# PEER expert loop: per-column GELU handshake, with the weighted diagonal built on the Vector engine

A Trainium2 kernel in raw Bass, reviewed for correctness before it was run.

## The reference

~~~python
import math, functools
import jax, jax.numpy as jnp
from jax import lax
import numpy as np
D_MODEL = 1024
BATCH = 1
SEQ = 256
DEPTH = 2
DEC_BATCH = 1
DEC_SEQ = 32
PAST_LEN = 512
CHUNK = 64
N_EVEN = (DEPTH + 1) // 2
N_ODD = DEPTH // 2
EPS = 1e-6
CONV_W = 4
A_HEADS = 4
A_DK = 128
A_DV = 128
A_WIDTH = A_HEADS * A_DV
B_WIDTH = 512
B_BLOCKS = 8
B_BLOCK = B_WIDTH // B_BLOCKS
RG_C = 8.0
AB_IN = 4 * A_WIDTH + 2 * A_HEADS + 2 * B_WIDTH
AB_SPLITS = [3 * A_WIDTH, 4 * A_WIDTH, 4 * A_WIDTH + A_HEADS, 4 * A_WIDTH + 2 * A_HEADS,
             4 * A_WIDTH + 2 * A_HEADS + B_WIDTH]
C_HEADS = 8
C_DH = 64
C_VD = 2 * C_DH
C_WIDTH = C_HEADS * C_VD
Q_BLOCK = 128
PEER_HEADS = 8
N_KEYS = 128
N_EXPERTS = N_KEYS * N_KEYS
PEER_TOPK = 16
PEER_DQ = 256
PEER_BLOCK = 256
kernel_name = 'hybrid_gdn_rglru_diffattn_peer_stream_step'
def rmsnorm(x, g):
    x32 = x.astype(jnp.float32)
    y = x32 * lax.rsqrt(jnp.mean(x32 * x32, axis=-1, keepdims=True) + EPS)
    return (y * g.astype(jnp.float32)).astype(x.dtype)
def l2norm(x):
    x32 = x.astype(jnp.float32)
    return x32 * lax.rsqrt(jnp.sum(x32 * x32, axis=-1, keepdims=True) + EPS)
def causal_conv(x, prev, w):
    t = x.shape[1]
    xp = jnp.concatenate([prev.astype(x.dtype), x], axis=1)
    out = sum(xp[:, j:j + t] * w[j] for j in range(CONV_W))
    return out, xp[:, -(CONV_W - 1):]
def gated_delta_rule(q, k, v, g, beta, s0, chunk):
    f32 = jnp.float32
    bsz, t, nh, _ = q.shape
    dv = v.shape[-1]
    n = t // chunk
    def to_chunks(a):
        a = a.astype(f32).reshape((bsz, n, chunk, nh) + a.shape[3:])
        return jnp.moveaxis(a, (1, 3), (0, 2))
    q, k, v, g, beta = (to_chunks(a) for a in (q, k, v, g, beta))
    gc = jnp.cumsum(g, axis=-1)
    pos = jnp.arange(chunk)
    lower = pos[:, None] >= pos[None, :]
    decay = jnp.exp(jnp.where(lower, gc[..., :, None] - gc[..., None, :], -jnp.inf))
    kb = k * beta[..., None]
    a_strict = jnp.where(pos[:, None] > pos[None, :],
                         jnp.einsum('nbhid,nbhjd->nbhij', kb, k) * decay, 0.0)
    lhs = a_strict + jnp.eye(chunk, dtype=f32)
    solve = functools.partial(lax.linalg.triangular_solve, left_side=True, lower=True)
    u = solve(lhs, v * beta[..., None])
    w = solve(lhs, kb * jnp.exp(gc)[..., None])
    qk = jnp.einsum('nbhid,nbhjd->nbhij', q, k) * decay
    def step(s, xs):
        q_c, k_c, u_c, w_c, gc_c, qk_c = xs
        v_new = u_c - jnp.einsum('bhck,bhkv->bhcv', w_c, s)
        o_c = (jnp.einsum('bhck,bhkv->bhcv', q_c * jnp.exp(gc_c)[..., None], s)
               + jnp.einsum('bhij,bhjv->bhiv', qk_c, v_new))
        g_last = gc_c[..., -1:]
        s = (s * jnp.exp(g_last)[..., None]
             + jnp.einsum('bhck,bhcv->bhkv', k_c * jnp.exp(g_last - gc_c)[..., None], v_new))
        return s, o_c
    s_fin, o = lax.scan(step, s0.astype(f32), (q, k, u, w, gc, qk))
    o = jnp.moveaxis(o, (0, 2), (1, 3)).reshape(bsz, t, nh, dv)
    return o, s_fin
def lru_combine(c1, c2):
    a1, b1 = c1
    a2, b2 = c2
    return a1 * a2, a2 * b1 + b2
def mixer_ab(h, conv_a_prev, s0, conv_b_prev, h0, w_in, w_out, a_conv_w, a_log, a_dt_bias,
             a_norm, b_conv_w, b_conv_b, b_ga_w, b_ga_b, b_gx_w, b_gx_b, b_lambda, chunk):
    f32 = jnp.float32
    bsz, t, _ = h.shape
    qkv, z, beta_l, alpha_l, xb, gb = jnp.split(h @ w_in, AB_SPLITS, axis=-1)
    qkv, conv_a_new = causal_conv(qkv, conv_a_prev, a_conv_w)
    q, k, v = jnp.split(jax.nn.silu(qkv), 3, axis=-1)
    q = l2norm(q.reshape(bsz, t, A_HEADS, A_DK)) * A_DK ** -0.5
    k = l2norm(k.reshape(bsz, t, A_HEADS, A_DK))
    v = v.reshape(bsz, t, A_HEADS, A_DV)
    beta = jax.nn.sigmoid(beta_l.astype(f32))
    g = -jnp.exp(a_log.astype(f32)) * jax.nn.softplus(alpha_l.astype(f32) + a_dt_bias.astype(f32))
    o, s_new = gated_delta_rule(q, k, v, g, beta, s0, chunk)
    o = rmsnorm(o, a_norm).astype(h.dtype) * jax.nn.silu(z.reshape(bsz, t, A_HEADS, A_DV))
    xc, conv_b_new = causal_conv(xb, conv_b_prev, b_conv_w)
    xc = xc + b_conv_b
    xblk = xc.reshape(bsz, t, B_BLOCKS, B_BLOCK)
    r = jax.nn.sigmoid(jnp.einsum('btni,nij->btnj', xblk, b_ga_w).reshape(bsz, t, B_WIDTH) + b_ga_b)
    i = jax.nn.sigmoid(jnp.einsum('btni,nij->btnj', xblk, b_gx_w).reshape(bsz, t, B_WIDTH) + b_gx_b)
    log_a = -RG_C * r.astype(f32) * jax.nn.softplus(-b_lambda.astype(f32))
    a = jnp.exp(log_a)
    u = jnp.sqrt(-jnp.expm1(2.0 * log_a)) * (i * xc).astype(f32)
    u = u.at[:, 0].add(a[:, 0] * h0.astype(f32))
    _, hs = lax.associative_scan(lru_combine, (a, u), axis=1)
    ob = hs.astype(h.dtype) * jax.nn.gelu(gb)
    out = jnp.concatenate([o.reshape(bsz, t, A_WIDTH), ob], axis=-1) @ w_out
    return out, conv_a_new, s_new.astype(h.dtype), conv_b_new, hs[:, -1].astype(h.dtype)
def diff_attn_block(q, k, v, q_pos, k_pos, lam, lam_init, norm_g):
    s = jnp.einsum('bqhcd,bkhcd->bhcqk', q.astype(jnp.float32), k.astype(jnp.float32)) * C_DH ** -0.5
    mask = (k_pos[None, :] // CHUNK) <= (q_pos[:, None] // CHUNK)
    p = jax.nn.softmax(jnp.where(mask, s, -jnp.inf), axis=-1)
    p = p[:, :, 0] - lam * p[:, :, 1]
    o = jnp.einsum('bhqk,bkhe->bqhe', p, v.astype(jnp.float32))
    return rmsnorm(o, norm_g) * (1.0 - lam_init)
def mixer_c(h, k_past, v_past, q_pos, k_pos, w_qkv, w_out, lq1, lk1, lq2, lk2, norm_g, lam_init):
    f32 = jnp.float32
    bsz, t, _ = h.shape
    q, k, v = jnp.split(h @ w_qkv, 3, axis=-1)
    q = q.reshape(bsz, t, C_HEADS, 2, C_DH)
    k = k.reshape(bsz, t, C_HEADS, 2, C_DH)
    v = v.reshape(bsz, t, C_HEADS, C_VD)
    lam = (jnp.exp(jnp.sum(lq1.astype(f32) * lk1.astype(f32)))
           - jnp.exp(jnp.sum(lq2.astype(f32) * lk2.astype(f32))) + lam_init)
    if k_past is None:
        outs = []
        for qs in range(0, t, Q_BLOCK):
            qe = min(qs + Q_BLOCK, t)
            outs.append(diff_attn_block(q[:, qs:qe], k[:, :qe], v[:, :qe], q_pos[qs:qe], k_pos[:qe],
                                        lam, lam_init, norm_g))
        o = jnp.concatenate(outs, axis=1)
    else:
        k_all = jnp.concatenate([k_past.astype(h.dtype), k], axis=1)
        v_all = jnp.concatenate([v_past.astype(h.dtype), v], axis=1)
        o = diff_attn_block(q, k_all, v_all, q_pos, k_pos, lam, lam_init, norm_g)
    out = o.reshape(bsz, t, C_WIDTH).astype(h.dtype) @ w_out
    return out, k, v
def peer(h, w_query, sub_keys, u_emb, v_emb):
    f32 = jnp.float32
    bsz, t, d = h.shape
    n_tok = bsz * t
    pad = (-n_tok) % PEER_BLOCK
    hb = jnp.pad(h.reshape(n_tok, d), ((0, pad), (0, 0))).reshape(-1, PEER_BLOCK, d)
    def block(xb):
        qry = (xb @ w_query).astype(f32).reshape(PEER_BLOCK, PEER_HEADS, 2, PEER_DQ // 2)
        sc = jnp.einsum('thpd,pnd->thpn', qry, sub_keys.astype(f32))
        s1, i1 = lax.top_k(sc[:, :, 0], PEER_TOPK)
        s2, i2 = lax.top_k(sc[:, :, 1], PEER_TOPK)
        cand_s = (s1[..., :, None] + s2[..., None, :]).reshape(PEER_BLOCK, PEER_HEADS, PEER_TOPK * PEER_TOPK)
        cand_i = (i1[..., :, None] * N_KEYS + i2[..., None, :]).reshape(PEER_BLOCK, PEER_HEADS, PEER_TOPK * PEER_TOPK)
        top_s, sel = lax.top_k(cand_s, PEER_TOPK)
        idx = jnp.take_along_axis(cand_i, sel, axis=-1)
        gate = jax.nn.softmax(top_s, axis=-1)
        act = jax.nn.gelu(jnp.einsum('thed,td->the', u_emb[idx], xb).astype(f32))
        return jnp.einsum('the,thed->td', (gate * act).astype(xb.dtype), v_emb[idx])
    return lax.map(block, hb).reshape(-1, d)[:n_tok].reshape(bsz, t, d)
def trunk(x, st_a_conv, st_a_delta, st_b_conv, st_b_h, c_k, c_v, p, past):
    t = x.shape[1]
    chunk = min(CHUNK, t)
    q_pos = past + jnp.arange(t)
    k_pos = jnp.arange(past + t)
    a_conv, a_delta, b_conv, b_h, new_k, new_v = [], [], [], [], [], []
    for l in range(DEPTH):
        j = l // 2
        h = rmsnorm(x, p['norm_mix'][l])
        if l % 2 == 0:
            out, ca, sd, cb, hb = mixer_ab(
                h, st_a_conv[j], st_a_delta[j], st_b_conv[j], st_b_h[j],
                p['ab_w_in'][j], p['ab_w_out'][j], p['a_conv_w'][j], p['a_log'][j], p['a_dt_bias'][j],
                p['a_norm'][j], p['b_conv_w'][j], p['b_conv_b'][j], p['b_gate_a_w'][j], p['b_gate_a_b'][j],
                p['b_gate_x_w'][j], p['b_gate_x_b'][j], p['b_lambda'][j], chunk)
            a_conv.append(ca)
            a_delta.append(sd)
            b_conv.append(cb)
            b_h.append(hb)
        else:
            lam_init = 0.8 - 0.6 * math.exp(-0.3 * l)
            out, kn, vn = mixer_c(
                h, None if c_k is None else c_k[j], None if c_v is None else c_v[j], q_pos, k_pos,
                p['c_w_qkv'][j], p['c_w_out'][j], p['c_lambda_q1'][j], p['c_lambda_k1'][j],
                p['c_lambda_q2'][j], p['c_lambda_k2'][j], p['c_norm'][j], lam_init)
            new_k.append(kn)
            new_v.append(vn)
        x = x + out
        x = x + peer(rmsnorm(x, p['norm_ffn'][l]), p['peer_w_query'][l], p['peer_sub_keys'][l],
                     p['peer_u'][l], p['peer_v'][l])
    y = rmsnorm(x, p['norm_final'])
    return (y, jnp.stack(a_conv), jnp.stack(a_delta), jnp.stack(b_conv), jnp.stack(b_h),
            jnp.stack(new_k), jnp.stack(new_v))
def setup_inputs(seed: int = 0) -> dict:
    key = jax.random.key(seed)
    ks = jax.random.split(key, 40)
    f32 = jnp.float32
    d = D_MODEL
    def nrm(i, shape, scale):
        return jax.random.normal(ks[i], shape, f32) * scale
    def gain(i, shape):
        return 1.0 + 0.02 * jax.random.normal(ks[i], shape, f32)
    a_log = jnp.log(jax.random.uniform(ks[9], (N_EVEN, A_HEADS), f32, 1.0, 16.0))
    dt = jnp.exp(jax.random.uniform(ks[10], (N_EVEN, A_HEADS), f32, math.log(1e-3), math.log(1e-1)))
    a_dt_bias = dt + jnp.log(-jnp.expm1(-dt))
    ar = jax.random.uniform(ks[18], (N_EVEN, B_WIDTH), f32, 0.9, 0.999) ** (1.0 / RG_C)
    b_lambda = jnp.log(ar) - jnp.log1p(-ar)
    return {
        'x_prompt': nrm(0, (BATCH, SEQ, d), 1.0),
        'x_sample': nrm(1, (DEC_BATCH, DEC_SEQ, d), 1.0),
        'state_a_conv': nrm(2, (N_EVEN, DEC_BATCH, CONV_W - 1, 3 * A_WIDTH), 1.0),
        'state_a_delta': nrm(3, (N_EVEN, DEC_BATCH, A_HEADS, A_DK, A_DV), 0.1),
        'state_b_conv': nrm(4, (N_EVEN, DEC_BATCH, CONV_W - 1, B_WIDTH), 1.0),
        'state_b_rglru': nrm(5, (N_EVEN, DEC_BATCH, B_WIDTH), 0.5),
        'cache_c_k': nrm(6, (N_ODD, DEC_BATCH, PAST_LEN, C_HEADS, 2, C_DH), 1.0),
        'cache_c_v': nrm(7, (N_ODD, DEC_BATCH, PAST_LEN, C_HEADS, C_VD), 1.0),
        'norm_mix': gain(8, (DEPTH, d)),
        'norm_ffn': gain(11, (DEPTH, d)),
        'norm_final': gain(12, (d,)),
        'ab_w_in': nrm(13, (N_EVEN, d, AB_IN), d ** -0.5),
        'ab_w_out': nrm(14, (N_EVEN, A_WIDTH + B_WIDTH, d), (A_WIDTH + B_WIDTH) ** -0.5),
        'a_conv_w': nrm(15, (N_EVEN, CONV_W, 3 * A_WIDTH), CONV_W ** -0.5),
        'a_log': a_log,
        'a_dt_bias': a_dt_bias,
        'a_norm': gain(16, (N_EVEN, A_DV)),
        'b_conv_w': nrm(17, (N_EVEN, CONV_W, B_WIDTH), CONV_W ** -0.5),
        'b_conv_b': nrm(19, (N_EVEN, B_WIDTH), 0.02),
        'b_gate_a_w': nrm(20, (N_EVEN, B_BLOCKS, B_BLOCK, B_BLOCK), B_BLOCK ** -0.5),
        'b_gate_a_b': nrm(21, (N_EVEN, B_WIDTH), 0.02),
        'b_gate_x_w': nrm(22, (N_EVEN, B_BLOCKS, B_BLOCK, B_BLOCK), B_BLOCK ** -0.5),
        'b_gate_x_b': nrm(23, (N_EVEN, B_WIDTH), 0.02),
        'b_lambda': b_lambda,
        'c_w_qkv': nrm(24, (N_ODD, d, 3 * C_WIDTH), d ** -0.5),
        'c_w_out': nrm(25, (N_ODD, C_WIDTH, d), C_WIDTH ** -0.5),
        'c_lambda_q1': nrm(26, (N_ODD, C_DH), 0.1),
        'c_lambda_k1': nrm(27, (N_ODD, C_DH), 0.1),
        'c_lambda_q2': nrm(28, (N_ODD, C_DH), 0.1),
        'c_lambda_k2': nrm(29, (N_ODD, C_DH), 0.1),
        'c_norm': gain(30, (N_ODD, C_VD)),
        'peer_w_query': nrm(31, (DEPTH, d, PEER_HEADS * PEER_DQ), d ** -0.5),
        'peer_sub_keys': nrm(32, (DEPTH, 2, N_KEYS, PEER_DQ // 2), (PEER_DQ // 2) ** -0.5),
        'peer_u': nrm(33, (DEPTH, N_EXPERTS, d), d ** -0.5),
        'peer_v': nrm(34, (DEPTH, N_EXPERTS, d), PEER_HEADS ** -0.5),
    }
def reference(x_prompt, x_sample, state_a_conv, state_a_delta, state_b_conv, state_b_rglru,
              cache_c_k, cache_c_v, norm_mix, norm_ffn, norm_final, ab_w_in, ab_w_out, a_conv_w,
              a_log, a_dt_bias, a_norm, b_conv_w, b_conv_b, b_gate_a_w, b_gate_a_b, b_gate_x_w,
              b_gate_x_b, b_lambda, c_w_qkv, c_w_out, c_lambda_q1, c_lambda_k1, c_lambda_q2,
              c_lambda_k2, c_norm, peer_w_query, peer_sub_keys, peer_u, peer_v):
    p = dict(norm_mix=norm_mix, norm_ffn=norm_ffn, norm_final=norm_final, ab_w_in=ab_w_in,
             ab_w_out=ab_w_out, a_conv_w=a_conv_w, a_log=a_log, a_dt_bias=a_dt_bias, a_norm=a_norm,
             b_conv_w=b_conv_w, b_conv_b=b_conv_b, b_gate_a_w=b_gate_a_w, b_gate_a_b=b_gate_a_b,
             b_gate_x_w=b_gate_x_w, b_gate_x_b=b_gate_x_b, b_lambda=b_lambda, c_w_qkv=c_w_qkv,
             c_w_out=c_w_out, c_lambda_q1=c_lambda_q1, c_lambda_k1=c_lambda_k1,
             c_lambda_q2=c_lambda_q2, c_lambda_k2=c_lambda_k2, c_norm=c_norm,
             peer_w_query=peer_w_query, peer_sub_keys=peer_sub_keys, peer_u=peer_u, peer_v=peer_v)
    bp = x_prompt.shape[0]
    dt = x_prompt.dtype
    z_a_conv = jnp.zeros((N_EVEN, bp, CONV_W - 1, 3 * A_WIDTH), dt)
    z_a_delta = jnp.zeros((N_EVEN, bp, A_HEADS, A_DK, A_DV), dt)
    z_b_conv = jnp.zeros((N_EVEN, bp, CONV_W - 1, B_WIDTH), dt)
    z_b_h = jnp.zeros((N_EVEN, bp, B_WIDTH), dt)
    (y_prompt, pa_conv, pa_delta, pb_conv, pb_h, pc_k, pc_v) = trunk(
        x_prompt, z_a_conv, z_a_delta, z_b_conv, z_b_h, None, None, p, 0)
    (y_sample, sa_conv, sa_delta, sb_conv, sb_h, sc_k, sc_v) = trunk(
        x_sample, state_a_conv, state_a_delta, state_b_conv, state_b_rglru, cache_c_k, cache_c_v,
        p, cache_c_k.shape[2])
    return (y_prompt, y_sample, pa_conv, pa_delta, pb_conv, pb_h, pc_k, pc_v,
            sa_conv, sa_delta, sb_conv, sb_h, sc_k, sc_v)
_drawn_inputs = setup_inputs
def setup_inputs(seed=0):
    import zlib
    import numpy as np
    out = dict(_drawn_inputs(seed))
    spreads = {}
    factors = {'norm_final': 8.328, 'b_gate_a_b': 11.561, 'b_gate_x_b': 3.495, 'c_norm': 8.74}
    for name, (base, spread) in spreads.items():
        noise = np.random.default_rng([zlib.crc32(name.encode()), seed]).standard_normal(out[name].shape)
        drawn = base * np.exp(spread * noise) if base else spread * noise
        out[name] = __import__('jax').numpy.asarray(drawn.astype(out[name].dtype))
    for name, factor in factors.items():
        out[name] = (out[name] * factor).astype(out[name].dtype)
    return out
~~~

## The kernel before

This version passed the check below.

Parts that the change does not touch are left out, as marked.

~~~python
import math
from contextlib import ExitStack
D = 1024
KT = D // 128
NP = 256
NS = 32
NT = NP + NS
H = 4
HC = 8
PAST = 512
EPS = 1e-6
TOPK = 16
NKEY = 128
PH = 8
WSLOTS = 4
UVS = 8
NEG = -1e30
B_IN, B_OUT0, B_Q0 = 0, 24, 32
B_QKV, B_OUT1, B_Q1 = 48, 72, 80
NBLK = 96
ARENA = 30700
C_CW, C_CB, C_AL, C_DT, C_LM, C_GA, C_GX, C_AN, C_CN, C_H0, NCOL = 0, 64, 68, 77, 86, 90, 94, 98, 99, 100, 104
TILES = {0: (0, 1, 2), 1: (0, 1, 2), 2: (2, 0, 1), 3: (0, 1, 2), 4: (2, 0, 1)}
LAM_INIT = 0.8 - 0.6 * math.exp(-0.3)
def build(nc, T, DEBUG=False):
    import concourse.bass as bass
    from concourse import mybir
    F, U = mybir.dt.float32, mybir.dt.uint32
    ALU, ACT, AX = mybir.AluOpType, mybir.ActivationFunctionType, mybir.AxisListType
    with ExitStack() as ctx:
        def sb(name, shape, dt=F):
            return ctx.enter_context(nc.sbuf_tensor("sb_" + name, shape, dt))
        sems = {}
        def S(name):
            if name not in sems:
                sems[name] = ctx.enter_context(nc.semaphore(name))
# ... lines 37 to 48 left out
        X = sb("X", [128, 3, D])
        Hn = sb("Hn", [128, 3, D])
        hT = sb("hT", [128, KT, 384])
        W = sb("W", [128, WSLOTS, KT * 128])
        gB = sb("gB", [128, D])
        cols = sb("cols", [128, NCOL])
        keysT = sb("keysT", [128, 2, 2, NKEY])
        ident = sb("ident", [128, 128])
        ones = sb("ones", [128, 128])
        bm16 = sb("bm16", [128, 128])
        bm32 = sb("bm32", [128, 128])
        bm64 = sb("bm64", [128, 128])
        mhalf = sb("mhalf", [128, 18])
        ss = sb("ss", [128, 18])
        rstd = sb("rstd", [128, 18])
        mixT = sb("mixT", [128, 8, 384])
        AR = sb("AR", [128, ARENA])
        PS = ctx.enter_context(nc.psum_tensor("PS", [128, 8, 512], F))
# ... lines 67 to 84 left out
        PJ = a(16, 294)
        CV = a(16, 291)
        QK = a(8, 291)
        RN = a(8, 291)
        QU, KU, VU = a(9, 128), a(9, 128), a(9, 128)
        Dm, DT, E = a(9, 128), a(9, 128), a(9, 128)
        KBE, KDEC, BV = a(9, 128), a(9, 128), a(9, 128)
        SZ = a(4, NT)
        GG = a(4, NT)
        S0, S1, S2 = a(4, 128), a(4, 128), a(4, 128)
        GW = a(2, 4, 128)
# ... lines 96 to 100 left out
        WBA = a(8, 8)
# ... lines 102 to 104 left out
        MX = mixT[:, :, :].rearrange("p a b -> p (a b)")
# ... lines 106 to 110 left out
        TD, TS, XM, NW = (b(9, 128) for _ in range(4))
        P2, P2T, P4, P4T, P8T = TD, TS, P1, P1T, TD
        VN = Dm
        VNm = TS[:, 0:4, :]
        ON = Am
        LR = Hn[:, :, :].rearrange("p a b -> p (a b)")
# ... lines 117 to 119 left out
        L3 = HTf[:, 0:4 * 291].rearrange("p (a b) -> p a b", b=291)
        L4 = HTf[:, 4 * 291:8 * 291].rearrange("p (a b) -> p a b", b=291)
        a = Arena()
        QZ = a(8 * 2, NT)
        KTt = a(8, NT)
        Vt = a(3, D)
        KC = a(8, PAST)
        VC = a(4, D)
        PP = a(2, 2 * 384)
        PC = a(2, 384)
        PTt = a(2, 384)
        OS = a(18, 128)
        lq = a(4, 64)
        la_ = a(64)
        msk = a(384)
        assert a.at <= ARENA
        b = Arena(16 * NT + 8 * NT + 3 * D + 8 * PAST + 4 * D)
        PPs = b(2, 544)
        b2 = Arena(b.at)
        PCs = b2(1, 544)
        a = Arena()
        UV = a(UVS, 2 * D)
        SC = a(2 * 16, NKEY)
        SCS = a(4, NKEY)
        QT = a(4, NT)
        assert a.at <= ARENA
        p = Arena(UVS * 2 * D)
        cand = p(8 * 16, 16)
        p = Arena(UVS * 2 * D + 36 * NKEY + 4 * NT)
        tm = p(2, NKEY)
        V1 = p(36, 16)
        IX = p(36, 16, dt=U)
        assert p.at <= ARENA, p.at
        idx = sb("idx", [128, 288], U)
        idst = sb("idst", [128, 16], U)
        gate = sb("gate", [128, 288])
        iota16 = sb("iota16", [128, 16])
        dots = sb("dots", [128, 8])
        gl = sb("gl", [128, 8])
        wt = sb("wt", [128, 8])
        DG = sb("DG", [128, UVS, 128])
        ZR = sb("ZR", [128, 512])
        RP = sb("RP", [128, 128])
        T2 = sb("T2", [128, 8 * 16 + 8 * 16 + 8 * 16 + 8 * 16 + 64])
        topv = T2[:, 0:128]
        sel = T2[:, 128:256].bitcast(U)
        ab = T2[:, 256:384].bitcast(U)
        i1f = T2[:, 384:512]
        gsum = T2[:, 512:520]
        BA = sm[:, 0:24]
        AL, TH, MN, EX, SR, SQ_, PL, SP = (sm[:, 24 + 13 * i:24 + 13 * (i + 1)] for i in range(8))
        BE, GC, NGC, EGC, BEG, DEC, EAL, G9 = (sm[:, 130 + 9 * i:139 + 9 * i] for i in range(8))
        EGL = sm[:, 204:213]
        CLM = sm[:, 214:218]
        HB = sm[:, 218:226]
        egls = sm[:, 226:230]
        hlast = sm[:, 232:240]
        def blkw(s, k):
            return W[:, s, 128 * k:128 * k + 128]
        def unit(v, u):
            return v[:, u, :]
        BT = [(0, 4), (4, 8), (8, 9)]
        INV = ["a2", "n2", "n4", "n8", "x1", "m1", "x2", "m2", "x3", "m3"]
        INV_A = {"a2": 1, "n2": 1, "n4": 1, "n8": 0, "x1": 1, "m1": 0, "x2": 1, "m2": 0, "x3": 1, "m3": 0}
        INV_V = {"a2": 1, "n2": 1, "n4": 1, "n8": 1, "x1": 0, "m1": 1, "x2": 0, "m2": 1, "x3": 0, "m3": 1}
        def inv_count(has, st, bt):
            n = 0
            for i, name in enumerate(INV):
                for t in range(3):
                    n += has[name]
                    if i == st and t == bt:
                        return n
        block = ctx.enter_context(nc.Block())
        @block.sync
        def _(eng):
            d = nc.sync.dma_start
            for t in range(3):
                d(X[:, t, :], T["x"][:, t, :]).then_inc(S(f"x_in{t}"), 16)
            d(gB[:, :], T["gains"][0:1, :].to_broadcast([128, D])).then_inc(S("gain"), 16)
            for s in range(WSLOTS):
                d(W[:, s, :], T["w"][s]).then_inc(S(f"w_in{s}"), 16)
            def stream(b0, b1):
                with eng.Fori(0, (b1 - b0) // WSLOTS) as i:
                    for s in range(WSLOTS):
                        eng.wait_ge(S("blk"), i * WSLOTS + (b0 + s + 1 - WSLOTS))
                        d(W[:, s, :], T["w"][bass.ds(i * WSLOTS + (b0 + s), 1), :, :]
                          .rearrange("a p n -> (a p) n")).then_inc(S(f"w_in{s}"), 16)
            stream(WSLOTS, B_OUT0)
            eng.wait_ge(S("cso"), 2)
            d(T["o_conv"], CSo.rearrange("p a b -> p (a b)")).then_inc(S("out"), 16)
            stream(B_OUT0, B_Q0 + WSLOTS)
            eng.wait_ge(S("Hn"), 3)
            d(gB[:, :], T["gains"][1:2, :].to_broadcast([128, D])).then_inc(S("gain"), 16)
            eng.wait_ge(S("sfin"), 2)
# ... lines 214 to 217 left out
            stream(B_Q0 + WSLOTS, B_QKV + WSLOTS)
            eng.wait_ge(S("Hn"), 6)
            d(gB[:, :], T["gains"][2:3, :].to_broadcast([128, D])).then_inc(S("gain"), 16)
            eng.wait_ge(S("x_new"), 6)
# ... lines 222 to 224 left out
            stream(B_QKV + WSLOTS, B_OUT1 + WSLOTS)
            eng.wait_ge(S("Hn"), 9)
            d(gB[:, :], T["gains"][3:4, :].to_broadcast([128, D])).then_inc(S("gain"), 16)
            eng.wait_ge(S("ev1"), 16)
# ... lines 229 to 231 left out
            stream(B_OUT1 + WSLOTS, NBLK)
            eng.wait_ge(S("Hn"), 12)
            d(gB[:, :], T["gains"][4:5, :].to_broadcast([128, D])).then_inc(S("gain"), 16)
            for i, t in enumerate(TILES[4]):
                eng.wait_ge(S("Hn"), 12 + i + 1)
                d(T["o_y"][:, t, :], Hn[:, t, :]).then_inc(S("out"), 16)
            if DEBUG:
                d(T["dbg"], X[:, :, :]).then_inc(S("out"), 16)
            eng.wait_ge(S("out"), 16 * (9 + DEBUG))
        @block.gpsimd
        def _(eng):
            g = nc.gpsimd
            ch = Chain(eng, "pool_own")
            for m, v in ((ident, 0.0), (ones, 1.0), (bm16, 1.0), (bm32, 1.0), (bm64, 1.0), (mhalf, -0.5), (ZR, 0.0)):
                ch.add(g.memset(m[:, :], v))
            ch.add(g.memset(RP[:, :], 0.0))
# ... lines 248 to 250 left out
            ch.add(g.memset(PJ[:, :, 0:3], 0.0))
            ch.add(g.iota(iota16[:, :], pattern=[[1, 16]], base=0, channel_multiplier=0,
                          allow_small_or_imprecise_dtypes=True))
            ch.settle()
            ch.add(g.affine_select(out=ident[:, :], in_=ident[:, :], compare_op=ALU.not_equal, fill=1.0,
                                   base=0, pattern=[[-1, 128]], channel_multiplier=1))
            for r in range(-3, 4):
                ch.link(g.affine_select(out=RP[:, :], in_=RP[:, :], compare_op=ALU.not_equal, fill=1.0,
                                        base=32 * r, pattern=[[-1, 128]], channel_multiplier=1))
            for m, n in ((bm16, 16), (bm32, 32), (bm64, 64)):
                v = m[:, :].rearrange("p (a b) -> p a b", b=n)
                ch.link(g.affine_select(out=v, in_=v, compare_op=ALU.is_ge, fill=0.0, base=0,
                                        pattern=[[-n, 128 // n], [0, n]], channel_multiplier=1))
                ch.add(g.affine_select(out=v, in_=v, compare_op=ALU.is_ge, fill=0.0, base=n - 1,
                                       pattern=[[n, 128 // n], [0, n]], channel_multiplier=-1))
            ch.add(g.affine_select(out=LTp, in_=LTp, compare_op=ALU.is_ge, fill=0.0, base=0,
                                   pattern=[[1, 128]], channel_multiplier=-1))
            ch.add(g.affine_select(out=MDT, in_=MDT, compare_op=ALU.is_ge, fill=NEG, base=0,
                                   pattern=[[1, 128]], channel_multiplier=-1))
            ch.add(g.affine_select(out=MDs, in_=MDs, compare_op=ALU.is_ge, fill=NEG, base=-1,
                                   pattern=[[-1, 128]], channel_multiplier=1))
            ch.settle()
# ... lines 273 to 340 left out
            def peer(l):
                def gather(cols_, half, refill):
# ... lines 343 to 345 left out
                    for s in range(UVS):
# ... lines 347 to 349 left out
                        g.indirect_dma_start(UV[:, s, :], None, T[f"uv{l}"], bass.IndirectOffsetOnAxis(
                            ap=idst[:, 8 * half + s:8 * half + s + 1], axis=0)).then_inc(S(f"uv_in{s}"), 16)
                for un, (c0, n) in enumerate(((256, 2), (0, 8), (128, 8))):
                    eng.wait_ge(S("idx"), 3 * l + un + 1)
# ... lines 354 to 377 left out
        def _(eng):
# ... lines 379 to 401 left out
            def evac_hT(n):
                for i, t in enumerate(TILES[n]):
                    eng.wait_ge(S("tr"), 3 * n + i + 1)
                    s.activation(hT[:, 0:4, 128 * t:128 * t + 128],
                                 PS[:, 2 * t, :].rearrange("p (a b) -> p a b", b=128), ACT.Copy).then_inc(S("hT_a"), 1)
            squares(0)
            eng.wait_ge(par, 16 * 6)
# ... lines 409 to 418 left out
            for bb in range(24):
                eng.wait_ge(S("blk"), bb + 1)
                bank = PS[:, bb % 4, :]
                if bb < 12 or 16 <= bb < 20:
                    f = bb if bb < 12 else bb - 4
                    ch.add(s.activation(PJ[:, f, 3:259], bank[:, 0:NP], ACT.Copy))
                    s.activation(PJ[:, f, 262:294], bank[:, NP:NT], ACT.Copy).then_inc(S("ev0"), 1)
                elif bb < 16:
                    s.activation(SZ[:, bb - 12, :], bank[:, 0:NT], ACT.Silu).then_inc(S("ev0"), 1)
                else:
                    s.activation(GG[:, bb - 20, :], bank[:, 0:NT], ACT.Gelu_apprx_tanh).then_inc(S("ev0"), 1)
                if 2 <= bb < 14:
                    post_conv(bb - 2)
                if bb in (16, 17):
                    for i in range(4 * (bb - 16), 4 * (bb - 16) + 4):
                        eng.wait_ge(S("l2"), i + 1)
                        sc = 128.0 if i < 4 else 1.0
                        s.activation(RN[:, i, :], PS[:, 4 + i % 4, 0:291], ACT.Sqrt, bias=sc * EPS, scale=sc)\
                            .then_inc(S("l2_sqrt"), 1)
            eng.wait_ge(S("ba"), 1)
            ch.add(s.activation(TH[:, 0:9], BE, ACT.Tanh, scale=0.5))
            ch.add(s.activation(EAL, cols[:, C_AL:C_AL + 9], ACT.Exp))
            s.activation(EX, MN, ACT.Exp).then_inc(S("ba_exp"), 1)
            for i in range(8):
# ... lines 443 to 445 left out
                o = (L1, L2)[gt]
                s.activation(o[:, f, :], PS[:, 4 + i % 2, 0:291], ACT.Tanh, scale=0.5,
                             bias=HB[:, i:i + 1]).then_inc(S("gate_th"), 1)
            eng.wait_ge(S("log_a"), 4)
# ... lines 450 to 462 left out
            eng.wait_ge(S("lru_q"), 1)
            s.activation(L4, L4, ACT.Sqrt, scale=-0.5).then_inc(S("lru_sq"), 1)
            for bt, (u0, u1) in enumerate(BT):
                n = u1 - u0
                eng.wait_ge(S("at_mm"), bt + 1)
                s.activation(AT_[:, u0:u1, :], PS[:, (1, 4, 7)[bt], 0:128 * n].rearrange("p (a b) -> p a b", b=128),
                             ACT.Copy).then_inc(S("at"), 1)
            for bt, (u0, u1) in enumerate(BT):
                eng.wait_ge(S("kv_tr"), bt + 1)
                eng.wait_ge(S("aq"), 3)
                kb, vb = ((0, 2), (3, 5), (6, 6))[bt]
                for u in range(u0, u1):
                    c = 128 * (u - u0)
                    cv = c if bt < 2 else 128
                    ch.add(s.activation(KBE[:, u, :], PS[:, kb, c:c + 128], ACT.Copy, scale=BEG[:, u:u + 1]))
                    s.activation(BV[:, u, :], PS[:, vb, cv:cv + 128], ACT.Copy, scale=BE[:, u:u + 1])\
                        .then_inc(S("kbe"), 1)
            for st, name in enumerate(INV):
                for bt, (u0, u1) in enumerate(BT):
# ... lines 482 to 486 left out
                    def cp(dst, i):
                        return s.activation(dst[:, u0:u1, :], PS[:, bk + i, 0:128 * n]
                                            .rearrange("p (a b) -> p a b", b=128), ACT.Copy)
                    if name == "a2":
                        cp(P2, 0).then_inc(S("inv_a"), 1)
# ... lines 492 to 494 left out
                    elif name == "n4":
                        cp(P8T, 2).then_inc(S("inv_a"), 1)
                    else:
                        cp(XM, 0).then_inc(S("inv_a"), 1)
            for bt, (u0, u1) in enumerate(BT):
                n = u1 - u0
                eng.wait_ge(S("w_mm"), bt + 1)
                s.activation(NW[:, u0:u1, :], PS[:, (0, 4, 1)[bt], 0:128 * n].rearrange("p (a b) -> p a b", b=128),
                             ACT.Copy, scale=-1.0).then_inc(S("nw"), 1)
            for bt, bk in ((0, 2), (2, 3), (1, 5)):
                u0, u1 = BT[bt]
                n = u1 - u0
                eng.wait_ge(S("vn_mm"), (0, 2, 1)[bt] + 1)
                if bt == 2:
                    for h in range(4):
                        s.activation(VNm[:, h, :], PS[:, bk, 0:128], ACT.Copy, scale=bm32[:, 32 * h:32 * h + 1])
                s.activation(VN[:, u0:u1, :], PS[:, bk, 0:128 * n].rearrange("p (a b) -> p a b", b=128),
                             ACT.Copy).then_inc(S("vn"), 1)
            for bt, (u0, u1) in enumerate(BT):
                eng.wait_ge(S("o_mm"), (1, 3, 2)[bt])
                for u in range(u0, u1):
                    s.activation(TD[:, u, :], PS[:, (6, 1, 7)[bt], 128 * (u - u0):128 * (u - u0) + 128], ACT.Square,
                                 accum_out=ss[:, u:u + 1]).then_inc(S("o_ss"), 1)
            squares(1)
            evac_hT(1)
            def peer(l):
                def score(j):
                    eng.wait_ge(S("sc_mm"), 16 * l + j + 1)
                    bk = PS[:, j % 4, :]
                    h, pt = j // 2, j % 2
                    q = 32 * (h % 4)
                    ch.add(s.activation(SC.rearrange("p (t m) n -> p t m n", t=2)[:, :, j, :],
                                 bk[:, 0:256].rearrange("p (t n) -> p t n", t=2), ACT.Copy))
                    s.activation(SCS[q:q + 32, 2 * (h // 4) + pt, :], bk[q:q + 32, 256:384], ACT.Copy)\
                        .then_inc(S("sc"), 1)
                bq = (B_Q0, B_Q1)[l]
                for j in range(16):
                    eng.wait_ge(S("blk"), bq + j + 1)
                    s.activation(QT[:, j % 4, :], PS[:, 4 + j % 2, 0:NT], ACT.Copy).then_inc(S("qt"), 1)
                    if j >= 1:
                        score(j - 1)
                score(15)
                def gate_exp(un):
                    eng.wait_ge(S("gmax"), 3 * l + un + 1)
                    c0, nh = ((256, 2), (0, 8), (128, 8))[un]
                    s.activation(gate[:, c0:c0 + 16 * nh], gate[:, c0:c0 + 16 * nh], ACT.Exp).then_inc(S("gexp"), 1)
                gate_exp(0)
                gate_exp(1)
                base = 72 * l
                for un, n in enumerate((2, 8, 8)):
                    if un == 1:
                        gate_exp(2)
                    with eng.Fori(0, n) as i:
                        for gq in range(4):
                            o = 4 * (gq % 2)
                            eng.wait_ge(S("dots"), i * 4 + (base + gq + 1))
                            s.activation(gl[:, o:o + 4], dots[:, o:o + 4], ACT.Gelu_apprx_tanh)\
                                .then_inc(S("gelu"), 1)
                            eng.wait_ge(S("wts"), i * 4 + (base + gq + 1))
                            for c in range(4):
                                s.activation(DG[:, o + c, :], ident[:, :], ACT.Copy, scale=wt[:, o + c:o + c + 1])\
                                    .then_inc(S("diag"), 1)
                    base += 4 * n
            peer(0)
            squares(2)
            evac_hT(2)
            eng.wait_ge(S("lam_s"), 1)
            s.activation(la_[:, 2:4], la_[:, 0:2], ACT.Exp).then_inc(S("lam_e"), 1)
            eng.wait_ge(S("l1_consts"), 1)
            for j in range(24):
                eng.wait_ge(S("blk"), B_QKV + j + 1)
                bank = PS[:, j % 4, :]
                if j < 8:
                    ch.add(s.activation(QZ[0:64, 2 * j, :], bank[0:64, 0:NT], ACT.Copy, scale=0.125))
                    s.activation(QZ[64:128, 2 * j + 1, :], bank[64:128, 0:NT], ACT.Copy, scale=0.125)\
                        .then_inc(S("ev1"), 1)
                elif j < 16:
                    s.activation(KTt[:, j - 8, :], bank[:, 0:NT], ACT.Copy).then_inc(S("ev1"), 1)
                else:
                    s.activation(Vt[:, :, 128 * (j - 16):128 * (j - 16) + 128],
                                 bank[:, 0:384].rearrange("p (t n) -> p t n", t=3), ACT.Copy).then_inc(S("ev1"), 1)
            for h in range(HC + 1):
                if h < HC:
                    q = h % 2
                    eng.wait_ge(S("smax"), h + 1)
                    for t in range(2):
                        for c in range(2):
                            w0, w1 = ((0, 128), (128, 384))[t]
                            s.activation(PP[:, q, 384 * c + w0:384 * c + w1], PS[:, 2 * q + c, w0:w1], ACT.Exp,
                                         bias=la_[:, 8 + 8 * q + 2 * t + c:9 + 8 * q + 2 * t + c],
                                         accum_out=la_[:, 24 + 8 * q + 2 * t + c:25 + 8 * q + 2 * t + c])\
                                .then_inc(S("sexp"), 1)
                if h >= 1:
                    q = (h - 1) % 2
                    eng.wait_ge(S("p_tr"), h)
                    s.activation(PTt[:, q, :], PS[:, 4 + q, 0:384], ACT.Copy).then_inc(S("pt"), 1)
            for gq in range(2):
                eng.wait_ge(S("ssmax"), gq + 1)
                for c in range(2):
                    s.activation(PPs[:, c, :], PS[:, 2 * c:2 * c + 2, :].rearrange("p a b -> p (a b)")[:, 0:544], ACT.Exp,
                                 bias=la_[:, 40 + c:41 + c], accum_out=la_[:, 44 + c:45 + c]).then_inc(S("ssexp"), 1)
                eng.wait_ge(S("ps_tr"), gq + 1)
                ch.add(s.activation(PTt.rearrange("p a b -> p (a b)")[:, 0:512], PS[:, 4, :], ACT.Copy))
                s.activation(PTt.rearrange("p a b -> p (a b)")[0:32, 512:640], PS[0:32, 5, 0:128], ACT.Copy)\
                    .then_inc(S("pts"), 1)
            eng.wait_ge(S("cn"), 1)
            for i in range(5):
                eng.wait_ge(S("o_tr"), i + 1)
                if i < 4:
                    t, hh = i // 2, i % 2
                    s.activation(mixT[:, 4 * hh:4 * hh + 4, 128 * t:128 * t + 128],
                                 PS[:, i, :].rearrange("p (a b) -> p a b", b=128), ACT.Copy,
                                 scale=la_[:, 50:51]).then_inc(S("mix1"), 1)
                else:
                    for gq in range(2):
                        for r in range(4):
                            s.activation(mixT[:, 4 * gq:4 * gq + 4, NP + 32 * r:NP + 32 * r + 32],
                                         PS[:, 4, 128 * gq:128 * gq + 128].rearrange("p (a b) -> p a b", b=32),
                                         ACT.Copy, scale=la_[:, 50:51]).then_inc(S("mix1"), 1)
            squares(3)
            evac_hT(3)
# ... lines 616 to 618 left out
        def _(eng):
            v = nc.vector
            ch = Chain(eng, "dve_own")
            def norm(n, last=False):
                for i, t in enumerate(TILES[n]):
                    eng.wait_ge(S("gain"), 16 * (n + 1))
                    eng.wait_ge(S("rstd"), 3 * n + i + 1)
                    v.scalar_tensor_tensor(out=Hn[:, t, :], in0=X[:, t, :], scalar=rstd[:, t:t + 1], in1=gB[:, :],
                                           op0=ALU.mult, op1=ALU.mult).then_inc(S("Hn"), 1)
                if last:
                    return
# ... lines 630 to 650 left out
            def conv(f):
                w = lambda j: cols[:, C_CW + 4 * f + j:C_CW + 4 * f + j + 1]
                if f < 12:
                    ch.link(v.tensor_scalar(CV[:, f, :], PJ[:, f, 0:291], w(0), None, ALU.mult))
                else:
                    ch.link(v.tensor_scalar(CV[:, f, :], PJ[:, f, 0:291], w(0), cols[:, C_CB + f - 12:C_CB + f - 11],
                                            ALU.mult, ALU.add))
# ... lines 658 to 750 left out
            for st, name in enumerate(INV):
                for bt, (u0, u1) in enumerate(BT):
# ... lines 753 to 758 left out
                    if name == "a2":
                        v.tensor_copy(P2T[:, u0:u1, :], src(1)).then_inc(S("inv_v"), 1)
                        continue
                    op = ALU.add if name[0] == "n" else ALU.subtract
                    if name != "m3":
                        ch.add(v.tensor_tensor(Tm[:, u0:u1, :], Tm[:, u0:u1, :], src(0), op))
# ... lines 765 to 789 left out
            for bt, (u0, u1) in enumerate(BT):
                eng.wait_ge(S("on_tr"), bt + 1)
                if bt < 2:
                    ch.add(v.scalar_tensor_tensor(out=mixT[:, 0:4, 128 * bt:128 * bt + 128],
                                           in0=PS[:, (2, 3)[bt], :].rearrange("p (a b) -> p a b", b=128),
                                           scalar=cols[:, C_AN:C_AN + 1], in1=SZ[:, :, 128 * bt:128 * bt + 128],
                                           op0=ALU.mult, op1=ALU.mult))
                else:
                    for r in range(4):
                        last = v.scalar_tensor_tensor(out=mixT[:, 0:4, NP + 32 * r:NP + 32 * r + 32],
# ... lines 800 to 803 left out
            def residual(l):
                for half in range(2):
                    eng.wait_ge(S("blk"), (B_OUT0, B_OUT1)[l] + 4 * half + 4)
                    for t in range(3):
                        o = X[:, t, 512 * half:512 * half + 512]
                        r = v.tensor_tensor(o, o, PS[:, 2 * t + half, :], ALU.add)
                        if half:
                            r.then_inc(S("x_new"), 1)
                        else:
                            ch.add(r)
                ch.settle()
# ... lines 815 to 829 left out
            def picks(l, un):
                c0, nh, r0 = ((256, 2, 32), (0, 8, 0), (128, 8, 16))[un]
                val = V1[:, r0:r0 + 2 * nh, :].rearrange("p (h c) k -> p h c k", c=2)
                ixs = IX[:, r0:r0 + 2 * nh, :].rearrange("p (h c) k -> p h c k", c=2)
# ... lines 834 to 836 left out
                flat = cand.rearrange("p a b -> p (a b)")
                top16(nh, lambda i: flat[:, 256 * i:256 * i + 256], lambda i: flat[:, 256 * i:256 * i + 256],
                      lambda i: topv[:, 16 * i:16 * i + 16], lambda i: sel[:, 16 * i:16 * i + 16])
                ch.settle()
                m = 16 * nh
                tv = topv[:, 0:m].rearrange("p (h s) -> p h s", s=16)
                gt = gate[:, c0:c0 + m].rearrange("p (h s) -> p h s", s=16)
                v.tensor_tensor(gt, tv, tv[:, :, 0:1].to_broadcast([128, nh, 16]), ALU.subtract)\
                    .then_inc(S("gmax"), 1)
                for part in range(2):
                    if part == 0:
                        ch.link(v.tensor_scalar(ab[:, 0:m], sel[:, 0:m], 4, None, ALU.logical_shift_right))
                    else:
                        ch.link(v.tensor_scalar(ab[:, 0:m], sel[:, 0:m], 15, None, ALU.bitwise_and))
                    c3 = cand[:, 0:m, :]
                    ch.link(v.tensor_tensor(c3, ab[:, 0:m].unsqueeze(2).to_broadcast([128, m, 16]),
                                            iota16[:, :].unsqueeze(1).to_broadcast([128, m, 16]), ALU.is_equal))
                    ch.link(v.tensor_tensor(cd, cd, ixs[:, :, part, :].unsqueeze(2).to_broadcast([128, nh, 16, 16]),
                                            ALU.mult))
                    o = (i1f, topv)[part]
                    if part == 1:
                        eng.wait_ge(S("gmax"), 3 * l + un + 1)
                    ch.link(v.tensor_reduce(o[:, 0:m], c3, AX.X, ALU.add))
                v.scalar_tensor_tensor(out=idx[:, c0:c0 + m], in0=i1f[:, 0:m], scalar=float(NKEY), in1=topv[:, 0:m],
                                       op0=ALU.mult, op1=ALU.add).then_inc(S("idx"), 1)
                eng.wait_ge(S("gexp"), 3 * l + un + 1)
                ch.link(v.tensor_reduce(gsum[:, 0:nh], gt, AX.X, ALU.add))
                ch.link(v.reciprocal(gsum[:, 0:nh], gsum[:, 0:nh]))
                ch.link(v.tensor_tensor(gt, gt, gsum[:, 0:nh].unsqueeze(2).to_broadcast([128, nh, 16]), ALU.mult))
            def peer(l):
                for j in range(16):
                    eng.wait_ge(S("sc"), 16 * l + j + 1)
                    top16(2, lambda t: SC[:, 16 * t + j, :], lambda t: tm[:, t, :],
                          lambda t: V1[:, 16 * t + j, :], lambda t: IX[:, 16 * t + j, :])
                top16(4, lambda i: SCS[:, i, :], lambda i: SC[:, 16 + i, :],
                      lambda i: V1[:, 32 + i, :], lambda i: IX[:, 32 + i, :])
                ch.settle()
                picks(l, 0)
                picks(l, 1)
                base, uv0 = 72 * l, 36 * l
                for un, (c0, n) in enumerate(((256, 2), (0, 8), (128, 8))):
                    xt = (2, 0, 1)[un]
                    if un == 1:
                        picks(l, 2)
                    with eng.Fori(0, n) as i:
                        def weights(gq):
                            o = 4 * (gq % 2)
                            eng.wait_ge(S("gelu"), i * 4 + (base + gq + 1))
                            v.tensor_tensor(wt[:, o:o + 4], gl[:, o:o + 4], gate[:, bass.ds(i * 16 + (c0 + 4 * gq), 4)],
                                            ALU.mult).then_inc(S("wts"), 1)
                        for gq in range(4):
                            for c in range(4):
                                sl = (4 * gq + c) % UVS
                                eng.wait_ge(S(f"uv_in{sl}"), i * 32 + 16 * (uv0 + gq // 2 + 1))
                                r = v.tensor_tensor_reduce(UV[:, sl, 0:D], UV[:, sl, 0:D], Hn[:, xt, :], 1.0, 0.0,
                                                           ALU.mult, ALU.add, dots[:, sl:sl + 1])
                                r.then_inc(S("dots" if c == 3 else "dots_in"), 1)
                            if gq:
                                weights(gq - 1)
                        weights(3)
                    base += 4 * n
                    uv0 += 2 * n
                    eng.wait_ge(S("acc"), 4 * l + (1, 3, 4)[un])
                    if un == 0:
                        for half in range(2):
                            v.tensor_copy(cand.rearrange("p a b -> p (a b)")[:, 512 * half:512 * half + 512],
                                          PS[:, half, :]).then_inc(S("ys"), 1)
                        eng.wait_ge(S("acc"), 4 * l + 2)
                    for half in range(2):
                        o = X[:, xt, 512 * half:512 * half + 512]
                        r = v.tensor_tensor(o, o, PS[:, (2, 4, 6)[un] + half, :], ALU.add)
                        if half:
                            r.then_inc(S("x_new"), 1)
                        else:
                            ch.add(r)
            peer(0)
            norm(2)
            eng.wait_ge(S("lq"), 16)
            ch.link(v.tensor_tensor(lq[:, 0:2, :], lq[:, 0:2, :], lq[:, 2:4, :], ALU.mult))
            v.tensor_reduce(la_[:, 0:2], lq[:, 0:2, :], AX.X, ALU.add).then_inc(S("lam_s"), 1)
            ch.link(v.tensor_scalar(la_[:, 50:51], cols[:, C_CN:C_CN + 1], 1.0 - LAM_INIT, None, ALU.mult))
            eng.wait_ge(S("lam_e"), 1)
            ch.link(v.tensor_tensor(la_[:, 4:5], la_[:, 3:4], la_[:, 2:3], ALU.subtract))
            v.tensor_scalar(la_[:, 4:5], la_[:, 4:5], -LAM_INIT, None, ALU.add).then_inc(S("cn"), 1)
            eng.wait_ge(S("cn"), 1)
            NL = la_[:, 4:5]
            for h in range(HC + 1):
                if h < HC:
                    q = h % 2
                    eng.wait_ge(S("s_qk"), h + 1)
                    ch.add(v.tensor_reduce(la_[:, 8 + 8 * q:10 + 8 * q], PS[:, 2 * q:2 * q + 2, 0:128], AX.X, ALU.max,
                                           negate=True))
                    v.tensor_reduce(la_[:, 10 + 8 * q:12 + 8 * q], PS[:, 2 * q:2 * q + 2, 128:384], AX.X, ALU.max,
                                    negate=True).then_inc(S("smax"), 1)
                if h >= 1:
                    q = (h - 1) % 2
                    L = la_[:, 24 + 8 * q:28 + 8 * q]
                    eng.wait_ge(S("sexp"), 4 * h)
                    ch.link(v.reciprocal(L, L))
                    L2v = L.rearrange("p (t c) -> p t c", c=2)
                    ch.add(v.tensor_scalar(L2v[:, :, 1:2], L2v[:, :, 1:2], NL, None, ALU.mult))
# ... lines 938 to 946 left out
                if h in (5, 8):
                    h4 = 0 if h == 5 else 4
                    eng.wait_ge(S("pv"), 4 + h4)
                    for t in range(2):
# ... lines 951 to 953 left out
            for gq in range(2):
# ... lines 955 to 957 left out
                L = la_[:, 44:46]
# ... lines 959 to 978 left out
        def _(eng):
            t_ = nc.tensor
            mm = t_.matmul
            def transposes(n):
                for i, t in enumerate(TILES[n]):
                    eng.wait_ge(S("Hn"), 3 * n + i + 1)
                    for k in range(KT):
                        r = t_.transpose(PS[:, 2 * t + k // 4, 128 * (k % 4):128 * (k % 4) + 128],
                                         Hn[:, t, 128 * k:128 * k + 128], ident[:, :])
                    r.then_inc(S("tr"), 1)
                eng.wait_ge(S("hT_a"), 3 * (n + 1))
# ... lines 990 to 1168 left out
            def peer(l):
# ... lines 1170 to 1190 left out
                for un, n in enumerate((2, 8, 8)):
# ... lines 1192 to 1194 left out
                    with eng.Fori(0, n) as i:
                        for c in range(16):
                            sl = c % UVS
                            eng.wait_ge(S("diag"), i * 16 + (base + c + 1))
                            mm(PS[:, a0, :], DG[:, sl, :], UV[:, sl, D:D + 512], start=False, stop=False,
                               skip_group_check=True)
                            mm(PS[:, a0 + 1, :], DG[:, sl, :], UV[:, sl, D + 512:2 * D], start=False, stop=False,
                               skip_group_check=True).then_inc(S(f"uv_free{sl}"), 1)
                    base += 16 * n
                    for half in range(2):
# ... lines 1205 to 1266 left out
            for gq in range(2):
# ... lines 1268 to 1277 left out
                for i in range(4):
                    t_.transpose(PS[:, 4, 128 * i:128 * i + 128], PCs[:, 0, 128 * i:128 * i + 128], ident[:, :])
                t_.transpose(PS[0:32, 5, 0:128], PCs[:, 0, 512:544], ident[:, :]).then_inc(S("ps_tr"), 1)
                eng.wait_ge(S("pts"), gq + 1)
                if gq:
# ... lines 1283 to 1344 left out
OUTS = {"o_y": (128, 3, 1024), "o_conv": (128, 96), "o_dp": (128, 512), "o_ds": (128, 512), "o_h": (128, 8),
        "o_k": (128, 8 * 288), "o_v": (128, 3 * 1024)}
def kernel(**inputs):
# ... lines 1348 to 1354 left out
    DBG = False
    if DBG:
        outs["dbg"] = (128, 3, 1024)
    F = mybir.dt.float32
    T = {k: nc.dram_tensor("in_" + k, v.shape, F, kind="ExternalInput").ap() for k, v in arrays.items()}
    T.update({k: nc.dram_tensor("out_" + k, s, F, kind="ExternalOutput").ap() for k, s in outs.items()})
# ... lines 1361 to 1377 left out
~~~

## The change

The expert loop used to work in groups of four columns. The Scalar engine applied GELU, the Vector engine multiplied by the gate, and the Scalar engine then built four scaled identity matrices. The new version works column by column: the Vector engine computes a dot product, the Scalar engine applies GELU to that one value, and the Vector engine builds the diagonal in a single `tensor_scalar` with GELU and gate as its two per-partition scalars. A static 16-column staging tile `gst` is filled once per trip, so only one dynamically addressed read of `gate` remains. This takes the 128-wide diagonal writes off the Scalar engine and removes the `wts` round trip.

~~~diff
--- before.py
+++ after.py
@@ -155,9 +155,9 @@
         gate = sb("gate", [128, 288])
         iota16 = sb("iota16", [128, 16])
         dots = sb("dots", [128, 8])
         gl = sb("gl", [128, 8])
-        wt = sb("wt", [128, 8])
+        gst = sb("gst", [128, 16])
         DG = sb("DG", [128, UVS, 128])
         ZR = sb("ZR", [128, 512])
         RP = sb("RP", [128, 128])
         T2 = sb("T2", [128, 8 * 16 + 8 * 16 + 8 * 16 + 8 * 16 + 64])
@@ -539,23 +539,18 @@
                     c0, nh = ((256, 2), (0, 8), (128, 8))[un]
                     s.activation(gate[:, c0:c0 + 16 * nh], gate[:, c0:c0 + 16 * nh], ACT.Exp).then_inc(S("gexp"), 1)
                 gate_exp(0)
                 gate_exp(1)
-                base = 72 * l
+                base = 288 * l
                 for un, n in enumerate((2, 8, 8)):
                     if un == 1:
                         gate_exp(2)
                     with eng.Fori(0, n) as i:
-                        for gq in range(4):
-                            o = 4 * (gq % 2)
-                            eng.wait_ge(S("dots"), i * 4 + (base + gq + 1))
-                            s.activation(gl[:, o:o + 4], dots[:, o:o + 4], ACT.Gelu_apprx_tanh)\
-                                .then_inc(S("gelu"), 1)
-                            eng.wait_ge(S("wts"), i * 4 + (base + gq + 1))
-                            for c in range(4):
-                                s.activation(DG[:, o + c, :], ident[:, :], ACT.Copy, scale=wt[:, o + c:o + c + 1])\
-                                    .then_inc(S("diag"), 1)
-                    base += 4 * n
+                        for c in range(16):
+                            eng.wait_ge(S("dots"), i * 16 + (base + c + 1))
+                            o = c % UVS
+                            s.activation(gl[:, o:o + 1], dots[:, o:o + 1], ACT.Gelu_apprx_tanh).then_inc(S("gelu"), 1)
+                    base += 16 * n
             peer(0)
             squares(2)
             evac_hT(2)
             eng.wait_ge(S("lam_s"), 1)
@@ -872,31 +867,26 @@
                       lambda i: V1[:, 32 + i, :], lambda i: IX[:, 32 + i, :])
                 ch.settle()
                 picks(l, 0)
                 picks(l, 1)
-                base, uv0 = 72 * l, 36 * l
+                base = 288 * l
                 for un, (c0, n) in enumerate(((256, 2), (0, 8), (128, 8))):
                     xt = (2, 0, 1)[un]
                     if un == 1:
                         picks(l, 2)
                     with eng.Fori(0, n) as i:
-                        def weights(gq):
-                            o = 4 * (gq % 2)
-                            eng.wait_ge(S("gelu"), i * 4 + (base + gq + 1))
-                            v.tensor_tensor(wt[:, o:o + 4], gl[:, o:o + 4], gate[:, bass.ds(i * 16 + (c0 + 4 * gq), 4)],
-                                            ALU.mult).then_inc(S("wts"), 1)
-                        for gq in range(4):
-                            for c in range(4):
-                                sl = (4 * gq + c) % UVS
-                                eng.wait_ge(S(f"uv_in{sl}"), i * 32 + 16 * (uv0 + gq // 2 + 1))
-                                r = v.tensor_tensor_reduce(UV[:, sl, 0:D], UV[:, sl, 0:D], Hn[:, xt, :], 1.0, 0.0,
-                                                           ALU.mult, ALU.add, dots[:, sl:sl + 1])
-                                r.then_inc(S("dots" if c == 3 else "dots_in"), 1)
-                            if gq:
-                                weights(gq - 1)
-                        weights(3)
-                    base += 4 * n
-                    uv0 += 2 * n
+                        v.tensor_copy(gst[:, :], gate[:, bass.ds(i * 16 + c0, 16)]).then_inc(S("gates"), 1)
+                        eng.wait_ge(S("gates"), i + (base // 16 + 1))
+                        for c in range(16):
+                            sl = c % UVS
+                            eng.wait_ge(S(f"uv_in{sl}"), i * 32 + 16 * (base // UVS + c // UVS + 1))
+                            v.tensor_tensor_reduce(UV[:, sl, 0:D], UV[:, sl, 0:D], Hn[:, xt, :], 1.0, 0.0,
+                                                   ALU.mult, ALU.add, dots[:, sl:sl + 1]).then_inc(S("dots"), 1)
+                            eng.wait_ge(S("gelu"), i * 16 + (base + c + 1))
+                            v.tensor_scalar(DG[:, sl, :], ident[:, :], gl[:, sl:sl + 1], gst[:, c:c + 1],
+                                            ALU.mult, ALU.mult).then_inc(S("diag"), 1)
+                        eng.wait_ge(S("diag"), i * 16 + (base + 16))
+                    base += 16 * n
                     eng.wait_ge(S("acc"), 4 * l + (1, 3, 4)[un])
                     if un == 0:
                         for half in range(2):
                             v.tensor_copy(cand.rearrange("p a b -> p (a b)")[:, 512 * half:512 * half + 512],
~~~

## The check

The check is the build for the chip, then a run in the instruction-level simulator with its race detector on. The run must end, and the outputs must be finite and agree with the reference within bounds. The ways it can end:

A. it passes
B. a data race: two accesses to the same memory (SBUF, PSUM or DRAM) that nothing orders, a PSUM bank conflict among them
C. a semaphore race: a wait that different increments can meet, or an increment or clear that is not ordered with a wait and can change what the wait sees
D. deadlock or hang: instructions wait on each other for ever, whether the build finds the cycle, the simulator stops, or the run times out
E. NaN or inf turns up in an output or on the way
F. wrong values: finite, but they differ from the reference by more than the check allows
G. a read of memory that was never written or still holds another tile's data, or an access out of bounds
H. the build refuses the kernel: no space, an operand or instruction that the hardware rules do not allow, or a check of the builder such as low-precision accumulation
I. the chip stops the program with an error

## The review, before the run

**Counts.** One peer has 2+8+8 = 18 trips of 16 columns, which is 288.
- `dots`, `gelu` and `diag` each rise by 16 per trip. Their waits are `i * 16 + (base + c + 1)`, with `base = 288 * l` and `base += 16 * n` on both engines.
- `diag` rose by 16 per trip before as well (four groups of four), so the Tensor engine's unchanged wait still fits.
- `gates` rises once per trip. Its wait is `i + (base // 16 + 1)`, and `base // 16` runs 0, 2, 10, then 18, 20, 28.
- `uv_in` needs `base // UVS`, which is 36l plus 2 per trip. That equals the old `uv0`, and `c // UVS` equals the old `gq // 2`.
- Each new count has one incrementing engine, and its target belongs to one column or trip.

**`gst`.** The copy is followed by the `gates` wait before any read. The next trip's overwrite comes after `eng.wait_ge(S("diag"), i * 16 + (base + 16))`, so all 16 readers have finished.

**`gate`.** The copy now reads `gate` at the top of the loop, earlier than `weights` did, so the last write in `picks` must already be complete. That write is `ch.link(v.tensor_tensor(gt, gt, ...))`. `link` must wait after its instruction, because `picks` reads `topv` in the plain `scalar_tensor_tensor` straight after a `link` that writes it. The exponentials are covered by `gexp`.

**`dots`.** The Vector engine waits for `gelu` of column c before going on, so the rewrite at c+8 follows the Scalar engine's read.

**`gl`.** This deserves the least trust, because the Scalar engine no longer waits on `wts` before rewriting a column. For c and c+8 the order is: `tensor_scalar(c)` raises `diag`, the Tensor engine's matmul raises `uv_free`, the refill gather raises `uv_in`, then `tensor_tensor_reduce(c+8)` raises `dots`, and the Scalar engine writes. This chain relies on the refill waiting for `uv_free`, which is not shown but which the old `DG` and `UV` reuse needed too. Across trips the end-of-trip `diag` wait closes it.

**`DG`.** The writer is now the Vector engine. Rewriting a slot follows its `uv_in` wait, so it follows the matmul that read the old diagonal. The Tensor engine reads only after `diag`.

**`UV`.** The in-place product writes columns 0:D and the matmul reads D:2D. The gather's data reaches the Tensor engine through `uv_in`, then `diag`.

**`ident`.** The Vector engine reads it here. GpSimd wrote it at the start, and Tensor-engine transposes that used it precede the projections and `blk` waits the Vector engine has already passed.

**Deadlock.** Column c needs its gather, then `dots`, `gelu` and `diag` in turn, and none depends on a later column. `gate_exp(2)` and `picks(l, 2)` both sit before the un=1 loop, so they still meet.

**Operands and space.** Both pointer scalars are fp32, and the Trainium skill's VectorE page only asks that two share a dtype. `conv` already uses this two-pointer form. `gst` costs 32 bytes per partition more than `wt`. The visible tensors total about 209,200 bytes, against roughly 208 KiB (212,992) usable on the SBUF page. More distinct loop expressions on the Vector engine mean more register work, but the Tensor engine already has sixteen such waits in its loop body.

**Numerics.** `ident * gl * gst` puts gl·gate on the diagonal and zero elsewhere, with the same rounding as before. All 128 columns of `DG` are written, so nothing uninitialised is read.

The remaining doubt is in code left out: a wait on a removed count such as `dots_in`, or a reuse of the name `gates`.

Chances: A 0.89, B 0.03, C 0.01, D 0.02, E 0.01, F 0.01, G 0.01, H 0.02, I 0.00.

Forecast: A

## The result

The version passed the check.

## Why

The run ended, the race detector raised nothing, and the outputs agreed with the reference. The reasons below come from the code. No variant with a wait left out is shown, so each slip named here is not run.

**Counts close to the last trip.** In layer 1, the last part has `base` = 288 + 32 + 128 = 448, and its last trip is i = 7.
- `dots`, `gelu` and `diag` end at 448 + 112 + 16 = 576, which is 36 trips of 16 columns.
- `gates` ends at 7 + 28 + 1 = 36.
- The final `uv_in` target is 224 + 16·(56 + 1 + 1) = 1152. That is 72 gathers per slot at 16 each.

Had the Scalar engine kept `base = 72 * l`, its `dots` waits for the first 216 columns of layer 1 would have been met by layer-0 increments. It could then read `dots` before the new value existed.

**`gst` is a single buffer, rewritten each trip.** The read after the copy is ordered by `eng.wait_ge(S("gates"), i + (base // 16 + 1))`. The rewrite is ordered by `eng.wait_ge(S("diag"), i * 16 + (base + 16))`. Without that last wait, the read for column 15 would have only program order on one engine between it and the next copy. Whether the detector objects to that pair on one engine is not shown.

**`gl` lost the `wts` wait.** The Scalar engine writes column c+8 only after `dots` for c+8. That instruction waits on `uv_in` for the refilled slot. The refill follows `uv_free`, and `uv_free` follows `diag` for column c, raised by the last reader of `gl` for c. The refill's own wait on `uv_free` is in lines left out. At the trip boundary, the end-of-trip `diag` wait gives the order directly.

**`UV` is written in place, then refilled.** The Vector engine waits for `gelu` of column c before the `tensor_scalar` that raises `diag`. The Scalar engine raises that `gelu` only after `dots` for c. So the in-place write to `UV[:, sl, 0:D]` has landed before the matmul and, given the refill's left-out wait on `uv_free`, before that slot is refilled. Moving the diagonal ahead of the `gelu` wait would leave `gl` stale.

**`DG` changed writer.** The Vector engine rewrites a slot after waiting on its `uv_in`. The refill behind that wait follows the matmul that read the old diagonal. The Tensor engine's wait `i * 16 + (base + c + 1)` on `diag` needed no change, because both versions raise `diag` once per column.

**`gate` is read earlier in the trip.** The last normalising write in `picks` goes through `ch.link`. Its placement elsewhere implies a wait after the instruction, but the definition of `link` is left out.

**Values.** Gate column `i * 16 + c0 + c` meets slot `c % UVS`, the same pairing as before. On the diagonal, `1 * gl * gst` is the same product as the old `gl * gate` copied through `ident`. Off the diagonal it is zero for finite operands.

**What the evidence does not settle.** The pass confirms that the left-out refill and Tensor-engine lines fit, but it does not show which of their waits are essential. Nothing shows whether the new form is faster.

## On a chip

The pass says nothing about speed. By the SBUF page of the Trainium skill, an fp32 SBUF-to-SBUF `tensor_scalar` can enter a 2-port mode that locks GpSimd out, which would hold up descriptor writing for the `indirect_dma_start` gathers; that costs time rather than correctness. No chip run is shown, so agreement there is not run.

## The review in hindsight

The forecast was right. The deciding step was the `gl` paragraph. The review saw that removing `wts` took away one order between the reader of column c and the Scalar engine's rewrite for c+8. It then traced another through `diag`, `uv_free`, `uv_in` and `dots`, and marked the one link that lay in lines left out. The `gst` paragraph was equally sound, naming the wait for each direction.

One gap is real. Under `UV` the review compared column ranges, "writes columns 0:D and the matmul reads D:2D", and followed the gather's data to the Tensor engine. It did not say what orders the in-place write of `UV[:, sl, 0:D]` before the refill gather overwrites the same bytes. `uv_free` comes from a matmul that never touches those columns. An order exists because `tensor_scalar` waits for `gelu`, which follows `dots`. That line was visible, and adding it would have closed the buffer up to the refill's left-out wait on `uv_free`.

## What to carry to other kernels

When a handshake semaphore is removed, list every buffer it ordered and find for each a remaining chain from the last reader to the next writer, including across the loop's trip boundary. A staging tile that one compute engine fills once per trip and then reads itself, like `gst`, needs a wait or an explicit drain in two places: between the fill and its first read, and between its last read and the next fill. When the unit of a count changes from groups to columns, recompute the base on every engine and evaluate the last trip of the last pass against the total number of increments.
